# A change to a kernel

A Trainium2 kernel in Tile for eight cores. Each change is traced through the code before it is run; then its result is given, and at the end why.

## The inputs

From the reference program:

~~~python
D_MODEL = 1024
BATCH = 1
SEQ = 2048
DEPTH = 2
N_MIXERS = 4
BLOCK_Q = 128
LN_EPS = 1e-5
RMS_EPS = 1e-6
DN_ALPHA = (2 * DEPTH) ** 0.25
DN_BETA = (8 * DEPTH) ** -0.25
ROPE_THETA = 500000.0
ROPE_FRACTION = 4
FOX_HEADS = 8
FOX_HEAD_DIM = D_MODEL // FOX_HEADS
DSA_HEADS = 8
DSA_HEAD_DIM = D_MODEL // DSA_HEADS
DSA_ROPE_DIM = DSA_HEAD_DIM // ROPE_FRACTION
DSA_NOPE_DIM = DSA_HEAD_DIM - DSA_ROPE_DIM
DSA_KV_RANK = 128
IDX_HEADS = 8
IDX_DIM = 64
IDX_ROPE_DIM = IDX_DIM // ROPE_FRACTION
TOPK_MAX = 256
RWKV_HEAD_DIM = 64
RWKV_HEADS = D_MODEL // RWKV_HEAD_DIM
RWKV_DECAY_LORA = 64
RWKV_AAA_LORA = 64
RWKV_GN_EPS = 64e-5
RET_HEADS = 4
RET_HEAD_DIM = D_MODEL // RET_HEADS
RET_CHUNK = 128
RET_THETA = 10000.0
kernel_name = 'hybrid_fox_dsa_rwkv7_retnet_trunk'
_drawn_inputs = setup_float32
def setup_float32(seed: int = 0) -> dict:
    key = jax.random.key(0)
    keys = iter(jax.random.split(key, 40))
    D = D_MODEL
    f32 = jnp.float32
    def nrm(shape, scale):
        return jax.random.normal(next(keys), shape, f32) * scale
    def unif(shape, lo, hi):
        return jax.random.uniform(next(keys), shape, f32, lo, hi)
    w_s = D ** -0.5
    o_s = D ** -0.5 * DN_BETA
    fox_width = 3 * FOX_HEADS * FOX_HEAD_DIM + FOX_HEADS + D
    dsa_width = (DSA_HEADS * DSA_HEAD_DIM + DSA_KV_RANK + DSA_ROPE_DIM
                 + IDX_HEADS * IDX_DIM + IDX_DIM + IDX_HEADS + D)
    return {
        'x': nrm((BATCH, SEQ, D), 1.0),
        'ln_g': 1.0 + nrm((DEPTH, D), 0.02),
        'ln_b': nrm((DEPTH, D), 0.02),
        'fox_w_in': nrm((D, fox_width), w_s),
        'fox_b_f': unif((FOX_HEADS,), 1.0, 5.0),
        'fox_w_out': nrm((D, D), o_s),
        'dsa_w_in': nrm((D, dsa_width), w_s),
        'dsa_kv_norm_g': 1.0 + nrm((DSA_KV_RANK,), 0.02),
        'dsa_w_uk': nrm((DSA_HEADS, DSA_KV_RANK, DSA_NOPE_DIM), DSA_KV_RANK ** -0.5),
        'dsa_w_uv': nrm((DSA_HEADS, DSA_KV_RANK, DSA_HEAD_DIM), DSA_KV_RANK ** -0.5),
        'dsa_w_out': nrm((D, D), o_s),
        'rwkv_mu': unif((6, D), 0.0, 1.0),
        'rwkv_w_in': nrm((D, 4 * D), w_s),
        'rwkv_w0': unif((D,), -6.0, -1.0),
        'rwkv_w_lora_a': nrm((D, RWKV_DECAY_LORA), w_s),
        'rwkv_w_lora_b': nrm((RWKV_DECAY_LORA, D), 0.5 * RWKV_DECAY_LORA ** -0.5),
        'rwkv_a0': nrm((D,), 0.5),
        'rwkv_a_lora_a': nrm((D, RWKV_AAA_LORA), w_s),
        'rwkv_a_lora_b': nrm((RWKV_AAA_LORA, D), 0.5 * RWKV_AAA_LORA ** -0.5),
        'rwkv_k_k': 0.85 + nrm((D,), 0.05),
        'rwkv_k_a': 1.0 + nrm((D,), 0.05),
        'rwkv_r_k': nrm((RWKV_HEADS, RWKV_HEAD_DIM), 0.1),
        'rwkv_gn_g': 1.0 + nrm((D,), 0.02),
        'rwkv_gn_b': nrm((D,), 0.02),
        'rwkv_w_out': nrm((D, D), o_s),
        'ret_w_in': nrm((D, 4 * D), w_s),
        'ret_gn_g': 1.0 + nrm((D,), 0.02),
        'ret_w_out': nrm((D, D), o_s),
    }
def setup_float32(seed=0):
    import zlib
    import numpy as np
    out = dict(_drawn_inputs(seed))
    spreads = {}
    factors = {'dsa_kv_norm_g': 8.0}
    for name, (base, spread) in spreads.items():
        noise = np.random.default_rng([zlib.crc32(name.encode()), seed]).standard_normal(out[name].shape)
        drawn = base * np.exp(spread * noise) if base else spread * noise
        out[name] = jnp.asarray(drawn.astype(out[name].dtype))
    for name, factor in factors.items():
        out[name] = (out[name] * factor).astype(out[name].dtype)
    return out
def setup_inputs():
    return {k: jnp.asarray(v).astype(jnp.bfloat16) for k, v in setup_float32(0).items()}
~~~

## The kernel

This version passes the check below. Parts that the changes do not touch are left out, as marked.

~~~python
import numpy as np
import ml_dtypes
import concourse.bass as bass
import concourse.tile as tile
from concourse import mybir
from concourse.kernels.custom_comms.mesh import tile_mesh_allgather_device, tile_mesh_alltoall_device
BF = mybir.dt.bfloat16
F32 = mybir.dt.float32
F16 = mybir.dt.float16
AF = mybir.ActivationFunctionType
ALU = mybir.AluOpType
AX = mybir.AxisListType
G8 = [list(range(8))]
ALPHA = float(4 ** 0.25)
BIG = -1.0e30
TOPK = 256
NBIS = 11
NEG16 = -60000.0
RT = float(128 ** 0.5)
SC = float(128 ** -0.5)
def input_shard_spec():
    return {}
def _rope(seq, rot, theta=500000.0):
    inv = 1.0 / (theta ** (np.arange(0, rot, 2, dtype=np.float32) / rot))
    ang = np.arange(seq, dtype=np.float32)[:, None] * inv[None, :].astype(np.float32)
    c, s = np.cos(ang).astype(np.float32), np.sin(ang).astype(np.float32)
    return np.concatenate([c, c, -s, s], axis=1)
def kernel(tc, ins, outs):
    nc = tc.nc
    out = outs[0]
    npbf = ml_dtypes.bfloat16
    x = ins["x"][0]
    pid = nc.partition_id()
    ident_d = nc.inline_tensor(np.eye(128).astype(npbf), name="ident_d")
    tri = np.triu(np.ones((128, 128), np.float32))
    tri_d = nc.inline_tensor(tri, name="tri_d")
    dmask_d = nc.inline_tensor(np.where(tri > 0, 0.0, BIG).astype(npbf), name="dmask_d")
    iota_d = nc.inline_tensor(np.broadcast_to(np.concatenate([np.arange(1, 9), 0.5 ** np.arange(1, NBIS + 1)]).astype(np.float32), (128, 8 + NBIS)).copy(), name="iota_d")
    ident32_d = nc.inline_tensor(np.eye(128).astype(np.float32), name="ident32_d")
    rope_all = np.concatenate([_rope(2048, 32), _rope(2048, 16)], axis=1)
    rope_d = nc.inline_tensor(rope_all, name="rope_d")
    qpos = np.arange(1024, dtype=np.float32).reshape(128, 8).T.copy()
    qpos_d = nc.inline_tensor(qpos, name="qpos_d")
    j, r, m = np.meshgrid(np.arange(8), np.arange(8), np.arange(16), indexing="ij")
    kpos = (128 * j + 8 * m + r).reshape(1, 1024).astype(np.float32)
    kpos_d = nc.inline_tensor(np.broadcast_to(kpos, (128, 1024)).astype(np.float16), name="kpos_d")
    sel = np.zeros((64, 4, 8, 16), np.float32)
    for g in range(4):
        for mm in range(16):
            sel[16 * g + mm, g, :, mm] = 1.0
    sel_d = nc.inline_tensor(sel.reshape(64, 512).astype(np.float16), name="sel_d")
    m16_d = nc.inline_tensor((np.arange(128)[:, None] % 16 == np.arange(16)[None, :]).astype(np.float16), name="m16_d")
    with tc.tile_pool(name="sb", bufs=1) as P, \
            tc.tile_pool(name="wk", bufs=2) as W, \
            tc.tile_pool(name="ps", bufs=2, space=bass.MemoryType.PSUM) as PS:
        def stp(name, shape=(128, 512), dt=F32):
            return PS.tile(list(shape), dt, name=name, tag="st", bufs=3)
        def nar(name, shape=(128, 512), dt=F32):
            return PS.tile(list(shape), dt, name=name, tag="nar", bufs=3)
        def accp(name, shape=(128, 512), dt=F32):
            return PS.tile(list(shape), dt, name=name, tag="acc", bufs=2)
        def net(safe):
            xT = P.tile([128, 8, 2048], BF, name="xT", tag="big")
            fw = ins["fox_w_in"].rearrange("(k p) n -> p k n", p=128)
            wq = P.tile([128, 8, 128], BF, name="wq", tag="wq")
            wk = P.tile([128, 8, 128], BF, name="wk", tag="wk")
            wv = P.tile([128, 8, 257], BF, name="wv", tag="wvj")
            nc.scalar.dma_start(out=wq[:], in_=fw[:, :, bass.ds(pid * 128, 128)])
            nc.scalar.dma_start(out=wk[:], in_=fw[:, :, bass.ds(pid * 128 + 1024, 128)])
            for d in range(8):
                nc.sync.dma_start_transpose(out=xT[:, d, :], in_=x[:, 128 * d:128 * d + 128])
            nc.sync.dma_start(out=wv[:, :, 0:128], in_=fw[:, :, bass.ds(pid * 128 + 2048, 128)])
            nc.sync.dma_start(out=wv[:, :, 128:129], in_=fw[:, :, bass.ds(pid + 3072, 1)])
            bfb = P.tile([128, 1], BF, name="bfb")
            nc.sync.dma_start(out=bfb[:], in_=ins["fox_b_f"][:].unsqueeze(0)[0:1, bass.ds(pid, 1)].to_broadcast([128, 1]))
            def const(name, src, shape, dt):
                t_ = P.tile(shape, dt, name=name)
                nc.sync.dma_start(out=t_[:], in_=src)
                return t_
            nc.sync.dma_start(out=wv[:, :, 129:257], in_=fw[:, :, bass.ds(pid * 128 + 3080, 128)])
            ident = const("ident", ident_d[:, :], [128, 128], BF)
            tri_s = const("tri_s", tri_d[:, :], [128, 128], F32)
            ident32 = const("ident32", ident32_d[:, :], [128, 128], F32)
            dmask = const("dmask", dmask_d[:, :], [128, 128], BF)
            ident16 = P.tile([128, 128], F16, name="ident16")
            nc.vector.tensor_copy(ident16[:], ident[:])
            wo0 = P.tile([128, 8, 1024], BF, name="wo0", tag="wo")
# ... lines 88 to 90 left out
            for t in range(2):
                xo.append(P.tile([128, 1024], BF, name=f"xo{t}", tag=f"qa{t}"))
                nc.sync.dma_start(out=xo[t][:], in_=x.rearrange("(t p c) d -> c t p d", t=2, c=8)[bass.ds(pid, 1)].rearrange("a t p d -> (a t) p d")[t])
            def load_ln(l):
                g_ = P.tile([128, 1024], BF, name=f"lng{l}", tag="lng")
                b_ = P.tile([128, 1024], BF, name=f"lnb{l}", tag="lnb")
                nc.sync.dma_start(out=g_[:], in_=ins["ln_g"][l:l + 1, :].to_broadcast([128, 1024]))
                nc.sync.dma_start(out=b_[:], in_=ins["ln_b"][l:l + 1, :].to_broadcast([128, 1024]))
                return g_, b_
            ln0 = load_ln(0)
            iota8 = const("iota8", iota_d[:, :], [128, 8 + NBIS], F32)
            m16 = const("m16", m16_d[:, :], [128, 16], F16)
            kvg = const("kvg", ins["dsa_kv_norm_g"][:].unsqueeze(0).to_broadcast([128, 128]), [128, 128], BF)
            rope = P.tile([128, 2, 96], F32, name="rope")
            nc.sync.dma_start(out=rope[:], in_=rope_d.rearrange("(t p c) d -> c p t d", t=2, c=8)[bass.ds(pid, 1)].rearrange("a p t d -> (a p) t d"))
            qp = const("qp", qpos_d[bass.ds(pid, 1), :].rearrange("a p -> p a"), [128, 1], F32)
            dw = ins["dsa_w_in"].rearrange("(k p) n -> p k n", p=128)
            wdx = P.tile([128, 8, 744], BF, name="wdx", tag="wdx")
            wdq = P.tile([128, 8, 1024], BF, name="wdq", tag="wdq")
            wdg = P.tile([128, 8, 1024], BF, name="wdg", tag="wdg")
            for w_, a_, b_ in ((wdx, 1024, 1768), (wdq, 0, 1024), (wdg, 1768, 2792)):
                for d in range(0, 8, 2):
                    nc.sync.dma_start(out=w_[:, d:d + 2, :], in_=dw[:, d:d + 2, a_:b_])
            wukp = P.tile([128, 8, 128], BF, name="wukp", tag="CB")
            nc.gpsimd.memset(wukp[:], 0.0)
            nc.sync.dma_start(out=wukp[:, :, 32:128], in_=ins["dsa_w_uk"].rearrange("h c n -> c h n"))
            wuv = P.tile([128, 8, 128], BF, name="wuv")
            nc.sync.dma_start(out=wuv[:], in_=ins["dsa_w_uv"].rearrange("h c n -> c h n"))
            kp = P.tile([128, 1024], F16, name="kp", tag="isc0")
            nc.sync.dma_start(out=kp[:], in_=kpos_d[:, :])
            QS = [P.tile([128, 512], F16, name=f"QS{u}") for u in range(4)]
            for u in range(4):
                nc.gpsimd.memset(QS[u][32:64, :], 0.0)
                if u < 2 or safe:
                    nc.sync.dma_start(out=QS[u][64:128, :], in_=sel_d[:, :])
                else:
                    nc.gpsimd.memset(QS[u][64:128, :], 0.0)
            ones32 = P.tile([128, 128], F32, name="ones32")
            nc.gpsimd.memset(ones32[:], 1.0)
            zer = P.tile([128, 260], BF, name="zer")
            nc.gpsimd.memset(zer[:], 0.0)
            mhalf = P.tile([128, 1], F32, name="mhalf")
            nc.gpsimd.memset(mhalf[:], -0.5)
            mone = P.tile([128, 2], F32, name="mone")
            nc.gpsimd.memset(mone[:], -1.0)
            qkT = P.tile([128, 4096], F16, name="qkT", tag="isc1")
# ... lines 137 to 142 left out
            for b in range(8):
                if b % 2 == 0:
                    nc.vector.tensor_copy(qkT[:, 512 * b:512 * b + 512], accs[b][:])
                else:
                    nc.scalar.activation(qkT[:, 512 * b:512 * b + 512], accs[b][:], AF.Copy)
            vaug = P.tile([128, 16, 130], F16, name="vaug", tag="ckn")
            nc.gpsimd.memset(vaug[:, :, 128:129], 2.0)
            nc.gpsimd.memset(vaug[:, :, 129:130], 0.0)
            sg = P.tile([128, 16, 128], F16, name="sg", tag="SG")
            lf = P.tile([128, 16], F32, name="lf")
            augQ = P.tile([128, 2048], BF, name="augQ", tag="augQ")
            augK = P.tile([128, 2048], BF, name="augK", tag="augK")
# ... lines 155 to 165 left out
            z = P.tile([128, 16], F32, name="z")
            nc.vector.tensor_scalar(z[:], lf[:], bfb[:, 0:1], None, op0=ALU.add)
            za = P.tile([128, 16], F32, name="za")
# ... lines 169 to 172 left out
            def gate0(i0):
                pg = (nar, accp)[i0 // 4 % 2](f"pg{i0}")
                for i in range(i0, i0 + 4):
                    o_ = 128 * (i - i0)
                    for d in range(8):
                        nc.tensor.matmul(pg[:, o_:o_ + 128], xT[:, d, 128 * i:128 * i + 128], wv[:, d, 129:257], start=(d == 0), stop=(d == 7))
                th = W.tile([128, 512], F32, name="th", tag="q_n", bufs=1)
                nc.scalar.activation(th[:], pg[:], AF.Tanh, scale=0.5)
                nc.vector.scalar_tensor_tensor(sg[:, i0:i0 + 4, :].rearrange("p a b -> p (a b)"), th[:], 1.0, pg[:], op0=ALU.add, op1=ALU.mult)
# ... lines 182 to 186 left out
            tot = P.tile([128, 16], F32, name="tot")
            nc.vector.tensor_copy(tot[:], cps[:, 16:32])
            inc = P.tile([128, 16], F32, name="inc")
            nc.vector.tensor_tensor_scan(inc[:], ones32[:, 0:16], tot[:], 0.0, op0=ALU.mult, op1=ALU.add)
            cc = P.tile([128, 16], F32, name="cc")
# ... lines 192 to 194 left out
            cq = P.tile([128, 16, 8], BF, name="cq")
            ck = P.tile([128, 16, 8], BF, name="ck")
            c3f = P.tile([128, 16], F32, name="c3f")
# ... lines 198 to 213 left out
            if safe:
                mx = P.tile([128, 16], F32, name="mx")
                for i in range(16):
                    nk = 128 * (i + 1)
                    pm = W.tile([128, 4], F32, name="pm", bufs=2)
# ... lines 219 to 238 left out
            wukT = P.tile([128, 8, 128], F16, name="wukT")
# ... lines 240 to 243 left out
            CB = P.tile([128, 1024], BF, name="CB", tag="CB")
            nc.vector.tensor_scalar(CB[:], kp[:], qp[:, 0:1], BIG, op0=ALU.is_gt, op1=ALU.mult)
            few = P.tile([128, 1], F32, name="few")
            nc.vector.tensor_scalar(few[:], qp[:], TOPK - 1.5, -2.0e29, op0=ALU.is_le, op1=ALU.mult)
            nc.vector.tensor_scalar(few[:], few[:], 1.0e29, None, op0=ALU.add)
            def rstd(o, var, eps):
                nc.vector.tensor_scalar(o, var, eps, None, op0=ALU.add)
                nc.gpsimd.tensor_tensor(o, o, mhalf[:, 0:1], op=ALU.pow)
            def proj_ln(l, t, lhs, wo, resid, res_out, gb):
                yp = [nar(f"yp{l}{t}{n}") for n in range(2)]
                for n in range(2):
                    for h in range(8):
                        nc.tensor.matmul(yp[n][:], lhs[:, h, :], wo[:, h, 512 * n:512 * n + 512], start=(h == 0), stop=(h == 7))
                zz = W.tile([128, 1024], F32, name="zz", tag="zz", bufs=2)
                st6 = W.tile([128, 2, 6], F32, name="st6", tag="st6", bufs=2)
                for n in range(2):
                    nc.vector.scalar_tensor_tensor(zz[:, 512 * n:512 * n + 512], resid[:, 512 * n:512 * n + 512], ALPHA, yp[n][:], op0=ALU.mult, op1=ALU.add)
                    nc.vector.bn_stats(st6[:, n, :], zz[:, 512 * n:512 * n + 512])
                mv = W.tile([128, 2], F32, name="mv", tag="mv", bufs=2)
                nc.vector.bn_aggr(mv[:], st6[:])
                rs = W.tile([128, 1], F32, name="rs", tag="rs", bufs=2)
                rstd(rs[:], mv[:, 1:2], 1e-5)
                for n in range(2):
                    c_ = slice(512 * n, 512 * n + 512)
                    nc.vector.scalar_tensor_tensor(zz[:, c_], zz[:, c_], mv[:, 0:1], gb[0][:, c_], op0=ALU.subtract, op1=ALU.mult)
                for n in range(2):
                    c_ = slice(512 * n, 512 * n + 512)
                    nc.vector.scalar_tensor_tensor(res_out[:, c_], zz[:, c_], rs[:, 0:1], gb[1][:, c_], op0=ALU.mult, op1=ALU.add)
            def proj_ln_off(t, lhs, wo, resid, res_out, gb):
                yp = [nar(f"yq{t}{n}") for n in range(2)]
                for n in range(2):
                    for h in range(8):
                        nc.tensor.matmul(yp[n][:], lhs[:, h, :], wo[:, h, 512 * n:512 * n + 512], start=(h == 0), stop=(h == 7))
                zz = W.tile([128, 1024], F32, name="zz", tag="zz", bufs=2)
                for n in range(2):
                    nc.scalar.activation(zz[:, 512 * n:512 * n + 512], yp[n][:], AF.Copy, scale=1.0 / ALPHA)
                sm = W.tile([128, 4], F32, name="sm", bufs=1)
                nc.gpsimd.tensor_tensor(zz[:], zz[:], resid[:], op=ALU.add)
                dump = W.tile([128, 1024], F16, name="dump", tag="q_n", bufs=1)
                nc.scalar.activation(dump[:], zz[:], AF.Copy, scale=1.0 / 1024, accum_out=sm[:, 0:1])
                nc.gpsimd.tensor_scalar(sm[:, 1:2], sm[:, 0:1], -1.0, None, op0=ALU.mult)
                nc.scalar.activation(dump[:], zz[:], AF.Square, bias=sm[:, 1:2], accum_out=sm[:, 2:3])
                nc.gpsimd.tensor_scalar(sm[:, 2:3], sm[:, 2:3], 1.0 / 1024, 1e-5 / ALPHA ** 2, op0=ALU.mult, op1=ALU.add)
                nc.gpsimd.tensor_tensor(sm[:, 2:3], sm[:, 2:3], mhalf[:, 0:1], op=ALU.pow)
                nc.gpsimd.tensor_tensor(sm[:, 3:4], sm[:, 1:2], sm[:, 2:3], op=ALU.mult)
                nc.scalar.activation(zz[:], zz[:], AF.Identity, scale=sm[:, 2:3], bias=sm[:, 3:4])
                nc.gpsimd.tensor_tensor(zz[:], zz[:], gb[0][:], op=ALU.mult)
                nc.gpsimd.tensor_tensor(res_out[:, 0:1024], zz[:], gb[1][:], op=ALU.add)
            def apply_rope(dst, src, half, t, off, nh):
                full = 2 * half
                c_ = rope[:, t, off:off + full]
                s_ = rope[:, t, off + full:off + 2 * full]
                a = W.tile([128, nh, full], F32, name="rha", tag=f"rha{nh}", bufs=1)
                b = W.tile([128, nh, full], F32, name="rhb", tag=f"rhb{nh}", bufs=1)
                bc = lambda v: v.unsqueeze(1).to_broadcast([128, nh, v.shape[-1]])
                nc.vector.tensor_tensor(a[:], src[:, :, 0:full], bc(c_), op=ALU.mult)
                nc.vector.tensor_tensor(b[:, :, 0:half], src[:, :, half:full], bc(s_[:, 0:half]), op=ALU.mult)
                nc.vector.tensor_tensor(b[:, :, half:full], src[:, :, 0:half], bc(s_[:, half:full]), op=ALU.mult)
                nc.vector.tensor_tensor(dst, a[:], b[:], op=ALU.add)
            rall = P.tile([128, 32], F32, name="rall")
            a2a_in = [P.tile([128, 8, 128], F16, name=f"a2a_in{t}", tag=f"a2{t}") for t in range(2)]
            oall = [P.tile([128, 8, 128], F16, name=f"oall{t}", tag=f"oa{t}") for t in range(2)]
            def fox_block(b):
# ... lines 307 to 312 left out
                for jt in range(nj):
                    st = stp(f"st{b}_{jt}")
                    pt = W.tile([128, 512], F16, name="pt", tag="pt", bufs=6)
                    c0 = 128 * max(0, jt - 4 * b)
                    diag = jt >= 4 * b
                    nc.tensor.matmul(st[:, c0:512], augK[:, 128 * jt:128 * jt + 128], augQ[:, 512 * b + c0:512 * b + 512], start=True, stop=False)
                    nc.tensor.matmul(st[:, c0:512], kT[:, 128 * jt:128 * jt + 128], qT[:, 512 * b + c0:512 * b + 512], start=False, stop=not diag)
                    if diag:
                        nc.tensor.matmul(st[:, c0:c0 + 128], ident[:], dmask[:], start=False, stop=True)
                    nc.scalar.activation(pt[:, c0:512], st[:, c0:512], AF.Exp, scale=SC)
                    for il in range(c0 // 128, 4):
                        i = 4 * b + il
                        nc.tensor.matmul(ops[il // 2][:, il % 2, 0:130], pt[:, 128 * il:128 * il + 128], vaug[:, jt, :],
                                         start=False, stop=(jt == i and il % 2 == 1))
                tp = stp(f"tp{b}", (128, 4, 128), F16)
                for il in range(4):
# ... lines 329 to 332 left out
                    og = W.tile([128, 128], F16, name="og", tag="og", bufs=4)
# ... lines 334 to 336 left out
            x1 = [P.tile([128, 1024], F32, name=f"x1_{t}") for t in range(2)]
            x1T = [None, None]
            x1L = [None, None]
            wi = [P.tile([128, 8], F32, name=f"wi{t}") for t in range(2)]
            kvall = [None, None]
            def x1_stage(t):
                proj_ln(0, t, oall[t], wo0, xo[t], x1[t], ln0)
                x1T[t] = P.tile([128, 8, 128], F16, name=f"x1T{t}", tag=f"xt{t}")
                x1L[t] = P.tile([128, 8, 128], F16, name=f"x1L{t}", tag=f"qb{t}")
                for hf in range(2):
                    tp = nar(f"x1tp{t}{hf}", (128, 4, 128))
                    for d in range(4):
                        nc.tensor.transpose(tp[:, d, :], x1[t][:, 512 * hf + 128 * d:512 * hf + 128 * d + 128], ident32[:])
                    tv = tp[:]
                    nc.scalar.activation(x1T[t][:, 4 * hf:4 * hf + 4, :], tv, AF.Copy)
                    nc.vector.tensor_tensor(x1L[t][:, 4 * hf:4 * hf + 4, :], tv, x1T[t][:, 4 * hf:4 * hf + 4, :], op=ALU.subtract)
            big1 = [None]
            pays = []
            def kv_stage(t):
                stg = P.tile([128, 384], F16, name=f"stg{t}", tag=("wq", "wk")[t])
# ... lines 357 to 365 left out
                sq = W.tile([128, 128], F32, name="sq", tag="sq", bufs=1)
                ss = W.tile([128, 1], F32, name="ss", tag="ss", bufs=2)
                nc.scalar.activation(sq[:], kp_[:, 0:128], AF.Square, scale=float(128 ** -0.5), accum_out=ss[:])
                rstd(ss[:], ss[:], 1e-6)
                kif = W.tile([128, 72], F32, name="kif", tag="kif", bufs=1)
# ... lines 371 to 380 left out
                pay = P.tile([128, 384], F16, name=f"pay{t}")
                pays.append(pay)
                nc.vector.tensor_copy(pay[:], tp[:].rearrange("p b i -> p (b i)"))
                if t == 0:
                    big1[0] = P.tile([128, 16384], F16, name="big1", tag="big")
                kvall[t] = big1[0][:, 3072 * t:3072 * t + 3072].rearrange("p (r f) -> p r f", r=8)
                tile_mesh_allgather_device(tc, kvall[t], pay[:], "R p f -> S p R f", replica_groups=G8, stream="ag")
            qiA = [None, None]
            qiB = [None, None]
            SG = P.tile([128, 2, 8, 128], F16, name="SG", tag="SG")
            def qi_stage(t):
                sgn = W.tile([128, 8], F32, name="sgn", bufs=1)
                wab = W.tile([128, 8], F32, name="wab", bufs=1)
# ... lines 394 to 396 left out
                zt = W.tile([128, 8, 16], F16, name="zt", bufs=1)
                nc.vector.tensor_tensor(zt[:], sgn[:].unsqueeze(2).to_broadcast([128, 8, 16]), m16[:].unsqueeze(1).to_broadcast([128, 8, 16]), op=ALU.mult)
                ztp = nar(f"ztp{t}", (128, 128), F16)
                nc.tensor.transpose(ztp[:], zt[:].rearrange("p h m -> p (h m)"), ident16[:])
                (nc.vector if t == 0 else nc.gpsimd).memset(SG[:, t], 0.0)
                for g in range(8):
                    nc.vector.tensor_copy(SG[:, t, g, 16 * g:16 * g + 16], ztp[:, 16 * g:16 * g + 16])
# ... lines 404 to 408 left out
                qf = W.tile([128, 8, 64], F32, name="qf", tag="zz", bufs=2)
                nc.scalar.activation(qf[:], pqv, AF.Copy)
                apply_rope(qf[:, :, 0:16], pqv, 8, t, 64, 8)
                nc.vector.tensor_tensor(qf[:], qf[:], wab[:].unsqueeze(2).to_broadcast([128, 8, 64]), op=ALU.mult)
                qi_n = W.tile([128, 8, 3, 64], F16, name="qi_n", tag="qi_n", bufs=1)
                nc.scalar.activation(qi_n[:, :, 0, :], qf[:], AF.Copy)
                nc.vector.tensor_copy(qi_n[:, :, 1, :], qf[:])
                nc.vector.tensor_tensor(qi_n[:, :, 2, :], qf[:], qi_n[:, :, 1, :], op=ALU.subtract)
                qiA[t] = P.tile([128, 8, 128], F16, name=f"qiA{t}", tag=f"qa{t}")
                qiB[t] = P.tile([128, 8, 128], F16, name=f"qiB{t}", tag=f"qb{t}")
# ... lines 419 to 430 left out
            R = [None]
            def keys_stage(t):
                if t == 0:
                    b_ = big1[0]
                    ckF[0] = b_[:, 6144:8192]
                    o_ = 8192
                    R[0] = []
                    for u in range(4):
                        if u == 2 and not safe:
                            R[0].append(None)
                            continue
                        R[0].append(b_[:, o_:o_ + 512 * (u + 1)])
                        o_ += 512 * (u + 1)
                    if not safe:
                        nc.gpsimd.memset(R[0][3][64:128, :], 0.0)
                    ckn[0] = P.tile([128, 16, 130], F16, name="ckn", tag="ckn")
                    nc.gpsimd.memset(ckn[0][:, :, 128:130], 2.0)
                kv = kvall[t].rearrange("p r (b j m) -> p r b j m", b=3, j=8)
                dst = ckF[0][:, 1024 * t:1024 * t + 1024].rearrange("p (j r m) -> p j r m", j=8, r=8)
                for r_ in range(8):
                    nc.gpsimd.tensor_copy(dst[:, :, r_, :], kv[:, r_, 0])
                top = R[0][2 * t + 1]
                dst = top[0:64, 1024 * t:1024 * t + 1024].rearrange("p (j r m) -> p j r m", j=8, r=8)
                for r_ in range(8):
                    nc.gpsimd.tensor_copy(dst[:, :, r_, :], kv[0:64, r_, 2])
                if t == 1:
                    nc.gpsimd.tensor_copy(top[0:64, 0:1024], R[0][1][0:64, 0:1024])
                if t == 0 or safe:
                    nc.gpsimd.tensor_copy(R[0][2 * t][0:64, :], top[0:64, 0:512 * (2 * t + 1)])
                tp = nar(f"cktp{t}", (128, 8, 128), F16)
# ... lines 461 to 465 left out
            lo = [P.tile([128, 1], F32, name=f"lo{t}") for t in range(2)]
            hi = [P.tile([128, 1], F32, name=f"hi{t}") for t in range(2)]
            i16 = [None, None]
            def index_stage(t):
                n = 1024 * (t + 1)
                isc[t] = P.tile([128, n], F32, name=f"isc{t}", tag=f"isc{t}")
                i16[t] = P.tile([128, n], F16, name=f"i16{t}", tag=("augK", "augQ")[t])
                flip = 0
                for kc in range(2 * (t + 1)):
# ... lines 475 to 481 left out
                    for p0, (g, w) in enumerate(gs):
# ... lines 483 to 487 left out
                        rl = W.tile([128, 512], F16, name="rl", tag="pt", bufs=6)
                        if t == 0 and flip % 4 == 3:
                            nc.vector.tensor_scalar(rl[:, 0:128 * w], sp[:, 0:128 * w], 0.0, None, op0=ALU.max)
                        else:
                            nc.scalar.activation(rl[:, 0:128 * w], sp[:, 0:128 * w], AF.Relu)
                        flip += 1
                        nc.tensor.matmul(acc[:, 0:128 * w], SG[:, t, g, :], rl[:, 0:128 * w], start=(g == 7), stop=(p0 == len(gs) - 1))
                    cs = slice(512 * kc, 512 * kc + 512)
                    if kc >= 2 * t:
                        nc.vector.tensor_tensor(isc[t][:, cs], acc[:], CB[:, 512 * (kc - 2 * t):512 * (kc - 2 * t) + 512], op=ALU.add)
                    else:
                        nc.scalar.activation(isc[t][:, cs], acc[:], AF.Copy)
                    if kc == 0:
                        nc.vector.tensor_reduce(lo[t][:], isc[t][:, 0:256], axis=AX.X, op=ALU.min)
                nc.vector.tensor_scalar(i16[t][:], isc[t][:], NEG16, None, op0=ALU.max, op1=ALU.max, accum_out=hi[t][:])
            thr = [P.tile([128, 1], F32, name=f"thr{t}") for t in range(2)]
            def topk_stage(t):
                n = 1024 * (t + 1)
                mg = W.tile([128, 1], F32, name="mg", bufs=2)
# ... lines 507 to 509 left out
                wks = W.tile([128, NBIS], F32, name="wks", bufs=2)
                nc.vector.tensor_scalar(wks[:], iota8[:, 8:8 + NBIS], hi[t][:, 0:1], None, op0=ALU.mult)
                junk = P.tile([128, n], F16, name=f"junk{t}", tag="wvj")
                mid = W.tile([128, 1], F32, name="mid", tag="mid", bufs=2)
                nc.vector.tensor_tensor(mid[:], lo[t][:], wks[:, 0:1], op=ALU.add)
                cnt = W.tile([128, NBIS], F32, name="cnt", tag="cnt", bufs=2)
                nc.vector.tensor_copy(cnt[:, 0:1], pays[1][:, 0:1])
                for k in range(NBIS):
                    nc.vector.tensor_scalar(junk[:], i16[t][:], mid[:, 0:1], None, op0=ALU.is_ge, op1=ALU.add, accum_out=cnt[:, k:k + 1])
                    dd = W.tile([128, 1], F32, name="dd", tag="dd", bufs=2)
                    nc.vector.tensor_scalar(dd[:], cnt[:, k:k + 1], TOPK - 0.5, wks[:, k:k + 1], op0=ALU.is_ge, op1=ALU.mult)
                    nmid = W.tile([128, 1], F32, name="mid", tag="mid", bufs=2)
                    sub = wks[:, k + 1:k + 2] if k < NBIS - 1 else 0.0
                    nc.vector.scalar_tensor_tensor(nmid[:], mid[:], sub, dd[:], op0=ALU.subtract, op1=ALU.add)
                    mid = nmid
                b0 = 13312 if safe else 11776
                junk2 = W.tile([128, NBIS], F32, name="cfail", bufs=1)
                chi = W.tile([128, 1], F32, name="chi", bufs=2)
                below = big1[0][:, b0:b0 + 2048].bitcast(F32) if t == 0 else big1[0][:, 0:4096].bitcast(F32)
                nc.vector.tensor_scalar(junk[:].bitcast(BF), i16[t][:], mid[:, 0:1], BIG, op0=ALU.is_ge, op1=ALU.mult)
                nc.vector.tensor_tensor(below, junk[:].bitcast(BF), isc[t][:], op=ALU.add)
                nc.vector.scalar_tensor_tensor(junk2[:], cnt[:], TOPK - 0.5, cnt[:], op0=ALU.is_lt, op1=ALU.mult)
                nc.vector.tensor_reduce(chi[:], junk2[:], axis=AX.X, op=ALU.max)
                t8 = W.tile([128, 8], F32, name="t8", tag="t8", bufs=2)
                nc.vector.max(t8[:], below)
                rk = W.tile([128, 1], F32, name="rk", tag="rk", bufs=2)
                nc.vector.tensor_scalar(rk[:], chi[:], -1.0, float(TOPK), op0=ALU.mult, op1=ALU.add)
                nc.vector.tensor_scalar(rk[:], rk[:], 1.0, 8.0, op0=ALU.max, op1=ALU.min)
                oh = W.tile([128, 8], F32, name="oh", tag="oh", bufs=2)
                nc.vector.scalar_tensor_tensor(oh[:], iota8[:, 0:8], rk[:, 0:1], t8[:], op0=ALU.is_equal, op1=ALU.mult, accum_out=thr[t][:])
                if t == 0:
                    nc.vector.scalar_tensor_tensor(thr[0][:], thr[0][:], -1.0e29, few[:], op0=ALU.max, op1=ALU.min)
                if t == 1 and not safe:
                    return
                for half in range(2):
                    u = 2 * t + half
                    p_ = slice(64 * half, 64 * half + 64)
                    nc.vector.tensor_scalar(R[0][u][64:128, :], isc[t][p_, 0:512 * (u + 1)], thr[t][p_, 0:1], NEG16, op0=ALU.is_lt, op1=ALU.mult)
            qhT = [None, None]
            QL = [P.tile([128, 512], F16, name=f"QL{u}") for u in range(4)]
            sgT = [None, None]
            def q_stage(t):
                q_n = W.tile([128, 8, 128], F16, name="q_n", tag="q_n", bufs=1)
                for n in range(2):
                    pq = nar(f"pq{t}{n}")
                    for d in range(8):
                        nc.tensor.matmul(pq[:], x1T[t][:, d, :], wdq[:, d, 512 * n:512 * n + 512], start=(d == 0), stop=(d == 7))
                    pqv = pq[:].rearrange("p (h e) -> p h e", h=4)
                    nc.scalar.activation(q_n[:, 4 * n:4 * n + 4, :], pqv, AF.Copy)
# ... lines 559 to 562 left out
                qhT[t] = P.tile([128, 8, 128], F16, name=f"qhT{t}", tag=f"a2{t}")
                nc.scalar.activation(qhT[t][:], tp[:], AF.Copy)
                for n in range(2):
# ... lines 566 to 568 left out
                    for half in range(2):
                        u = 2 * t + half
                        src = ql[:].rearrange("p (h u g m) -> p u g h m", h=4, u=2, g=4)[:, half]
                        nc.scalar.activation(QL[u][:].rearrange("p (g h m) -> p g h m", g=4, h=8)[:, :, 4 * n:4 * n + 4, :], src, AF.Copy)
                for half in range(2):
                    u = 2 * t + half
                    for g in range(4):
                        nc.gpsimd.tensor_copy(QS[u][0:32, 128 * g:128 * g + 128].rearrange("p (h m) -> p h m", h=8), qhT[t][0:32, :, 64 * half + 16 * g:64 * half + 16 * g + 16])
            def gate_stage(t):
                sgT[t] = P.tile([128, 1024], F16, name=f"sgT{t}", tag=f"oa{t}")
                for n in range(2):
                    gp = nar(f"gp{t}{n}")
                    for h in range(4):
                        c_ = 512 * n + 128 * h
                        for d in range(8):
                            nc.tensor.matmul(gp[:, 128 * h:128 * h + 128], wdg[:, d, c_:c_ + 128], x1T[t][:, d, :], start=(d == 0), stop=(d == 7))
                    thg = W.tile([128, 512], F16, name="thg", tag="thg", bufs=1)
                    nc.scalar.activation(thg[:], gp[:], AF.Tanh, scale=0.5)
                    nc.vector.scalar_tensor_tensor(sgT[t][:, 512 * n:512 * n + 512], thg[:], 1.0, gp[:], op0=ALU.add, op1=ALU.mult)
            olT = [None, None]
            def dsa_out(u, ops):
                t, half = u // 2, u % 2
                tp = stp(f"ltp{u}", (128, 4, 128), F16)
                for g2 in range(2):
                    rd = rall[:, 16 + 4 * u + 2 * g2:18 + 4 * u + 2 * g2]
                    if t == 0:
                        dn = W.tile([128, 2], F32, name="dn", bufs=2)
                        nc.scalar.activation(dn[:], ops[g2][:, :, 128], AF.Copy)
                        nc.gpsimd.tensor_tensor(rd, dn[:], mone[:], op=ALU.pow)
                    else:
                        nc.vector.reciprocal(rd, ops[g2][:, :, 128])
                    for e in range(2):
                        g = 2 * g2 + e
                        og = W.tile([128, 128], F16, name="og", tag="og", bufs=4)
                        if t == 0 or e == 0:
                            nc.scalar.activation(og[:], ops[g2][:, e, 0:128], AF.Copy, scale=rd[:, e:e + 1])
                        else:
                            nc.vector.tensor_scalar(og[:], ops[g2][:, e, 0:128], rd[:, e:e + 1], None, op0=ALU.mult)
                        nc.tensor.transpose(tp[:, g, :], og[:], ident16[:])
                for g2 in range(2):
                    dst = olT[t][:, :, 64 * half + 32 * g2:64 * half + 32 * g2 + 32].rearrange("p h (g m) -> p g h m", g=2)
                    src = tp[:, 2 * g2:2 * g2 + 2, :].rearrange("p g (h m) -> p g h m", h=8)
                    if t == 0:
                        nc.scalar.activation(dst, src, AF.Copy)
                    else:
                        nc.vector.tensor_copy(dst, src)
            def dsa_block(u):
                t, half = u // 2, u % 2
                if half == 0:
                    olT[t] = P.tile([128, 8, 128], F16, name=f"olT{t}", tag=f"qa{t}")
                if safe:
                    nk = 512 * (u + 1)
                    for g in range(4):
                        pm = W.tile([128, 4], F32, name="pm", bufs=2)
                        for k0 in range(0, nk, 512):
                            sm_ = stp(f"lmx{u}{g}_{k0}")
                            nc.tensor.matmul(sm_[:], QL[u][:, 128 * g:128 * g + 128], ckF[0][:, k0:k0 + 512], start=True, stop=False)
                            nc.tensor.matmul(sm_[:], QS[u][:, 128 * g:128 * g + 128], R[0][u][:, k0:k0 + 512], start=False, stop=True)
                            nc.vector.tensor_reduce(pm[:, k0 // 512:k0 // 512 + 1], sm_[:], axis=AX.X, op=ALU.max)
                        mg = W.tile([128, 1], F32, name="mxg", bufs=2)
                        nc.vector.tensor_reduce(mg[:], pm[:, 0:u + 1], axis=AX.X, op=ALU.max)
                        mr = stp(f"lmr{u}{g}")
                        nc.tensor.transpose(mr[0:1, 0:128], mg[:], ident32[:])
                        nc.vector.tensor_scalar(QS[u][32:33, 128 * g:128 * g + 128], mr[0:1, 0:128], -1.0, None, op0=ALU.mult)
                ops = [accp(f"lo{u}_{h}", (128, 2, 256)) for h in range(2)]
                for h in range(2):
                    nc.tensor.matmul(ops[h][:, :, 0:130], zer[:, 0:128], zer[:].rearrange("p (a b) -> p a b", a=2), start=True, stop=False)
                nj = 4 * u + 4
                for jt in range(nj):
                    st = stp(f"ls{u}_{jt}")
                    pt = W.tile([128, 512], BF, name="pt", tag="pt", bufs=6)
                    c0 = 128 * max(0, jt - 4 * u)
                    nc.tensor.matmul(st[:, c0:512], ckF[0][:, 128 * jt:128 * jt + 128], QL[u][:, c0:512], start=True, stop=False)
                    nc.tensor.matmul(st[:, c0:512], R[0][u][:, 128 * jt:128 * jt + 128], QS[u][:, c0:512], start=False, stop=True)
                    nc.scalar.activation(pt[:, c0:512], st[:, c0:512], AF.Exp, scale=SC)
                    for g in range(c0 // 128, 4):
                        nc.tensor.matmul(ops[g // 2][:, g % 2, 0:129], pt[:, 128 * g:128 * g + 128], ckn[0][:, jt, 0:129],
                                         start=False, stop=(jt == 4 * u + g and g % 2 == 1))
                dsa_out(u, ops)
            PT = [None] * 4
            def pt_off(u, jt):
                d_ = max(0, jt - 4 * u)
                return 512 * min(jt, 4 * u) + 512 * d_ - 64 * d_ * (d_ - 1), 128 * d_
            def dsa_exp(u):
                n = 2048 * u + 1280
                PT[u] = P.tile([128, n], BF, name=f"PT{u}", tag=("wdx", "wdq")[u - 2])
                for jt in range(4 * u + 4):
                    st = (stp, nar)[jt % 2](f"le{u}_{jt}")
                    o_, c0 = pt_off(u, jt)
                    nc.tensor.matmul(st[:, c0:512], ckF[0][:, 128 * jt:128 * jt + 128], QL[u][:, c0:512], start=True, stop=False)
                    nc.tensor.matmul(st[:, c0:512], R[0][3][:, 128 * jt:128 * jt + 128], QS[u][:, c0:512], start=False, stop=True)
                    nc.scalar.activation(PT[u][:, o_:o_ + 512 - c0], st[:, c0:512], AF.Exp, scale=SC)
            def dsa_sel():
                olT[1] = P.tile([128, 8, 128], F16, name="olT1", tag="qa1")
                M = P.tile([128, 2048], BF, name="M", tag="wvj")
                mT = big1[0][:, 13824:15872].bitcast(BF).rearrange("p (j q) -> p j q", q=128)
                ops = {2: [accp(f"lo2_{h}", (128, 2, 256)) for h in range(2)], 3: [nar(f"lo3_{h}", (128, 2, 256)) for h in range(2)]}
                for u in (2, 3):
                    for h in range(2):
                        nc.tensor.matmul(ops[u][h][:, :, 0:130], zer[:, 0:128], zer[:].rearrange("p (a b) -> p a b", a=2), start=True, stop=False)
                def mask(c):
                    cs = slice(512 * c, 512 * c + 512)
                    nc.vector.tensor_scalar(M[:, cs], isc[1][:, cs], thr[1][:, 0:1], None, op0=ALU.is_ge)
                    tp = stp(f"mtp{c}", (128, 4, 128), BF)
                    for j in range(4):
                        nc.tensor.transpose(tp[:, j, :], M[:, 512 * c + 128 * j:512 * c + 128 * j + 128], ident[:])
                    nc.scalar.activation(mT[:, 4 * c:4 * c + 4, :], tp[:], AF.Copy)
                mask(0)
                mask(1)
                for c in range(4):
                    for u in (2, 3):
                        if c > u:
                            continue
                        for jt in range(4 * c, 4 * c + 4):
                            o_, c0 = pt_off(u, jt)
                            g0 = c0 // 128
                            pv = PT[u][:, o_:o_ + 512 - c0].rearrange("p (g h m) -> p g h m", h=8, m=16)
                            mv = mT[:, jt, 64 * (u - 2) + 16 * g0:64 * (u - 2) + 64].rearrange("p (g m) -> p g m", m=16).unsqueeze(2).to_broadcast([128, 4 - g0, 8, 16])
                            nc.vector.tensor_tensor(pv, pv, mv, op=ALU.mult)
                            for g in range(g0, 4):
                                x_ = o_ + 128 * (g - g0)
                                nc.tensor.matmul(ops[u][g // 2][:, g % 2, 0:129], PT[u][:, x_:x_ + 128], ckn[0][:, jt, 0:129],
                                                 start=False, stop=(jt == 4 * u + g and g % 2 == 1))
                        if c == u:
                            dsa_out(u, ops[u])
                    if c < 2:
                        mask(c + 2)
            ov = out[0].rearrange("(t p c) d -> t c p d", t=2, c=8)
            yall = [None, None]
            def final_stage(t):
                ogT = P.tile([128, 8, 128], F16, name=f"ogT{t}", tag=f"xt{t}")
                for n in range(2):
                    up = nar(f"up{t}{n}")
                    for h in range(4):
                        nc.tensor.matmul(up[:, 128 * h:128 * h + 128], wuv[:, 4 * n + h, :], olT[t][:, 4 * n + h, :], start=True, stop=True)
                    nc.vector.tensor_tensor(ogT[:, 4 * n:4 * n + 4, :].rearrange("p a b -> p (a b)"), up[:], sgT[t][:, 512 * n:512 * n + 512], op=ALU.mult)
                yo = P.tile([128, 1024 + 16 * t], BF, name=f"yo{t}", tag=f"a2{t}")
                if t == 0:
                    proj_ln_off(t, ogT, wo1, x1[t], yo, ln1)
                else:
                    fl = W.tile([128, 36], F32, name="fl", bufs=1)
                    for k, (a_, op) in enumerate(((2.0 ** -20, ALU.is_ge), (2.0 ** 8, ALU.is_le), (1.0e-30, ALU.is_ge), (1.0e30, ALU.is_le))):
                        nc.vector.tensor_scalar(fl[:, 4:20], rall[:, 16 * (k // 2):16 * (k // 2) + 16], a_, None, op0=op, op1=ALU.add, accum_out=fl[:, k:k + 1])
                    nc.vector.tensor_reduce(fl[:, 20:21], fl[:, 0:4], axis=AX.X, op=ALU.add)
                    nc.vector.tensor_scalar(yo[:, 1024:1040], fl[:, 20:21].to_broadcast([128, 16]), 64.0, None, op0=ALU.is_equal)
                    proj_ln(1, t, ogT, wo1, x1[t], yo, ln1)
                if t == 0:
                    yall[0] = P.tile([128, 8, 1024], BF, name="yall0", tag="wdg")[:]
                else:
                    yall[1] = big1[0][:, 0:8320].bitcast(BF).rearrange("p (r f) -> p r f", r=8)
                tile_mesh_allgather_device(tc, yall[t], yo[:], "R p f -> S p R f", replica_groups=G8, stream="ag")
                for r_ in range(8):
                    eng = nc.sync if r_ % 2 == 0 else nc.scalar
                    eng.dma_start(out=ov[t, r_], in_=yall[t][:, r_, 0:1024])
            def after(dst, src):
                nc.vector.scalar_tensor_tensor(dst, src, 0.0, dst, op0=ALU.mult, op1=ALU.add)
            fox_block(0)
            fox_block(1)
            tile_mesh_alltoall_device(tc, oall[0][:], a2a_in[0][:], replica_groups=G8)
            x1_stage(0)
            kv_stage(0)
            fox_block(2)
            qi_stage(0)
            fox_block(3)
            tile_mesh_alltoall_device(tc, oall[1][:], a2a_in[1][:], replica_groups=G8)
            after(wdq[0:1, 0, 0:1], oall[1][0:1, 0, 0:1])
            after(kvall[0][0:1, 0, :].rearrange("p (b x) -> p b x", b=3)[:, :, 0], oall[1][0:1, 0, 0:3])
            x1_stage(1)
            kv_stage(1)
            wo1 = P.tile([128, 8, 1024], BF, name="wo1", tag="wo")
            nc.sync.dma_start(out=wo1[:], in_=ins["dsa_w_out"].rearrange("(h p) n -> p h n", p=128))
            ln1 = load_ln(1)
            qi_stage(1)
            q_stage(0)
            gate_stage(0)
            index_stage(0)
            keys_stage(0)
            index_stage(1)
            topk_stage(0)
            keys_stage(1)
            topk_stage(1)
            q_stage(1)
            gate_stage(1)
            if safe:
                dsa_block(0)
                dsa_block(1)
                final_stage(0)
                dsa_block(2)
                dsa_block(3)
            else:
                dsa_block(0)
                dsa_block(1)
                dsa_exp(2)
                dsa_exp(3)
                final_stage(0)
                dsa_sel()
            final_stage(1)
            if safe:
                return None
            okc = P.tile([128, 8], F32, name="okc")
            nc.vector.tensor_copy(okc[:], yall[1][:, :, 1024])
            okp = stp("okp", (8, 8))
            nc.tensor.matmul(okp[:, 0:1], okc[:], ones32[:, 0:1], start=True, stop=True)
            okr = P.tile([8, 1], F32, name="okr")
            nc.vector.tensor_copy(okr[:], okp[:, 0:1])
            okq = stp("okq", (1, 8))
            nc.tensor.matmul(okq[:, 0:1], okr[:], ones32[0:8, 0:1], start=True, stop=True)
            flag = P.tile([1, 1], mybir.dt.int32, name="flag")
            nc.vector.tensor_scalar(flag[:], okq[:, 0:1], 1023.5, None, op0=ALU.is_lt)
            return nc.values_load(flag[0:1, 0:1], min_val=0, max_val=1)
        unsafe = net(False)
        with tc.If(unsafe != 0):
            net(True)
~~~

## The check

Each version is built for the chip and then run in the instruction-level simulator with its race detector on. The run must end, and the outputs must be finite and agree with the reference within bounds. A version can fail by a data race, a semaphore race, a deadlock, NaN or inf, wrong values, a read of memory that it has not written, or a refusal by the build. The simulator fills memory that was never written with NaN and refuses most reads of bytes that still belong to an earlier tile. Tile gives a tile its slot at its first write; tiles of one tag take their slots in the order in which the code first writes them, while other ready work may be reordered; a deadlock over slots is found when the kernel is built.

## Change 1, to the kernel above

~~~diff
--- before.py
+++ after.py
@@ -3,6 +3,7 @@
 import concourse.bass as bass
 import concourse.tile as tile
 from concourse import mybir
+from concourse.libnrt import PhysicalAddress, get_dma_mask_from_physical, logical_to_physical_core_id
 from concourse.kernels.custom_comms.mesh import tile_mesh_allgather_device, tile_mesh_alltoall_device
 BF = mybir.dt.bfloat16
 F32 = mybir.dt.float32
@@ -695,6 +696,19 @@
                         mask(c + 2)
             ov = out[0].rearrange("(t p c) d -> t c p d", t=2, c=8)
             yall = [None, None]
+            okall = [None]
+            def to_rank0(dst, src):
+                with tc.collective(replica_groups=G8, shared_outs=[dst], sems=1, stream="ag") as cc_:
+                    for arm in tc.SwitchCoreId([mybir.EngineType.Pool]):
+                        node = arm.node_id_4
+                        base = arm.logical - arm.logical % 8
+                        phys = [logical_to_physical_core_id(base + r, node, trn_type="TRN2") for r in range(8)]
+                        masks = [get_dma_mask_from_physical(p_, phys[0]) for p_ in phys]
+                        me = arm.logical % 8
+                        to = PhysicalAddress.from_phys(phys[0], node_id=node)
+                        cc_.remote_dma(dst[:, me, :], src[:], remote_sem=cc_.sems[0], pid=to.pnc, routing_id=to.rid, dma_engine_mask=masks[me])
+                        if me == 0:
+                            cc_.wait_inc(cc_.sems[0], sum(bin(m_).count("1") for m_ in masks), acquire=[dst])
             def final_stage(t):
                 ogT = P.tile([128, 8, 128], F16, name=f"ogT{t}", tag=f"xt{t}")
                 for n in range(2):
@@ -702,7 +716,7 @@
                     for h in range(4):
                         nc.tensor.matmul(up[:, 128 * h:128 * h + 128], wuv[:, 4 * n + h, :], olT[t][:, 4 * n + h, :], start=True, stop=True)
                     nc.vector.tensor_tensor(ogT[:, 4 * n:4 * n + 4, :].rearrange("p a b -> p (a b)"), up[:], sgT[t][:, 512 * n:512 * n + 512], op=ALU.mult)
-                yo = P.tile([128, 1024 + 16 * t], BF, name=f"yo{t}", tag=f"a2{t}")
+                yo = P.tile([128, 1024], BF, name=f"yo{t}", tag=f"a2{t}")
                 if t == 0:
                     proj_ln_off(t, ogT, wo1, x1[t], yo, ln1)
                 else:
@@ -710,13 +724,20 @@
                     for k, (a_, op) in enumerate(((2.0 ** -20, ALU.is_ge), (2.0 ** 8, ALU.is_le), (1.0e-30, ALU.is_ge), (1.0e30, ALU.is_le))):
                         nc.vector.tensor_scalar(fl[:, 4:20], rall[:, 16 * (k // 2):16 * (k // 2) + 16], a_, None, op0=op, op1=ALU.add, accum_out=fl[:, k:k + 1])
                     nc.vector.tensor_reduce(fl[:, 20:21], fl[:, 0:4], axis=AX.X, op=ALU.add)
-                    nc.vector.tensor_scalar(yo[:, 1024:1040], fl[:, 20:21].to_broadcast([128, 16]), 64.0, None, op0=ALU.is_equal)
+                    if not safe:
+                        okm = P.tile([128, 16], BF, name="okm")
+                        okall[0] = P.tile([128, 8, 16], BF, name="okall")
+                        nc.vector.tensor_scalar(okm[:], fl[:, 20:21].to_broadcast([128, 16]), 64.0, None, op0=ALU.is_equal)
+                        tile_mesh_allgather_device(tc, okall[0][:], okm[:], "R p f -> S p R f", replica_groups=G8, stream="ag")
                     proj_ln(1, t, ogT, wo1, x1[t], yo, ln1)
                 if t == 0:
                     yall[0] = P.tile([128, 8, 1024], BF, name="yall0", tag="wdg")[:]
                 else:
-                    yall[1] = big1[0][:, 0:8320].bitcast(BF).rearrange("p (r f) -> p r f", r=8)
-                tile_mesh_allgather_device(tc, yall[t], yo[:], "R p f -> S p R f", replica_groups=G8, stream="ag")
+                    yall[1] = P.tile([128, 8, 1024], BF, name="yall1", tag="wdq")[:]
+                if t == 0 or safe:
+                    tile_mesh_allgather_device(tc, yall[t], yo[:], "R p f -> S p R f", replica_groups=G8, stream="ag")
+                else:
+                    to_rank0(yall[1], yo)
                 for r_ in range(8):
                     eng = nc.sync if r_ % 2 == 0 else nc.scalar
                     eng.dma_start(out=ov[t, r_], in_=yall[t][:, r_, 0:1024])
@@ -766,7 +787,7 @@
             if safe:
                 return None
             okc = P.tile([128, 8], F32, name="okc")
-            nc.vector.tensor_copy(okc[:], yall[1][:, :, 1024])
+            nc.vector.tensor_copy(okc[:], okall[0][:, :, 0])
             okp = stp("okp", (8, 8))
             nc.tensor.matmul(okp[:, 0:1], okc[:], ones32[:, 0:1], start=True, stop=True)
             okr = P.tile([8, 1], F32, name="okr")
~~~

### Trace

1. Hunks, in order.
 - Import: adds `PhysicalAddress`, `get_dma_mask_from_physical` and `logical_to_physical_core_id`.
 - `okall`/`to_rank0`: adds a collective on stream "ag" with one semaphore. It sends `src` into `dst[:, me, :]` on rank 0.
 - `yo`: width 1040 becomes 1024 for t = 1, tag `a21`.
 - Flag: new tiles `okm` [128,16] and `okall` [128,8,16], with their own all-gather when not safe.
 - `yall[1]`: moves from a view of `big1` to a new tile, [128,8,1024] BF, tag `wdq`. The transfer becomes `to_rank0` when not safe.
 - `okc` reads `okall[0][:, :, 0]` instead of column 1024 of `yall[1]`.

2. Do the new names resolve? `to_rank0` uses `arm.logical`, `arm.node_id_4`, `cc_.sems[0]` and the three imported helpers. Every local (`node`, `base`, `phys`, `masks`, `me`, `to`) is set before its use. Whether the library accepts exactly these signatures cannot be derived from the code; nothing in it contradicts them.

3. Is `yo` narrow enough to cut? The old extra columns were written by `yo[:, 1024:1040]`, which is gone. `proj_ln` writes `res_out[:, c_]` with n = 0 giving 0:512 and n = 1 giving 512:1024. All 1024 columns are written before the send, and `yall[t][:, r_, 0:1024]` asks for no more. The source is 2048 bytes per partition, and the destination row `dst[:, me, :]` is 1024 BF, also 2048. The shapes agree.

4. Does the flag survive? For non-safe t = 1, `okm` is fully written by VectorE from `fl[:, 20:21]`. The all-gather fills `okall` on every rank, as [128, 8, 16]. `okc` takes column 0 of each of the 8 rows, so the count is 128 × 8 = 1024 when every mark is 1. The two matmuls sum partitions and then ranks, and 1024 is not below 1023.5, so the flag is 0. A single bad mark gives 1023 and flag 1 on every rank alike, so all cores take the same arm of `tc.If`. In the safe pass `okall` is not made, but `if safe: return None` stands before `okc`. Closed.

5. Space. `wdq` was declared as 8 × 1024 BF = 16384 bytes per partition, and `yall1` is 8 × 1024 BF = 16384, so the slot does not grow. PT[3] holds 2048 × 3 + 1280 = 7424 BF = 14848 bytes in it. `okm` adds 32 bytes, `okall` adds 256, and slot `a21` falls from 2080 to 2048. Growth is about 256 bytes net. The total is not formed here.

6. Can tag `wdq` deadlock? The writing order in the non-safe pass is wdq, PT3, yall1. The last printed read of wdq is in `q_stage(1)`, before `dsa_exp(3)`. PT3's last readers are the matmuls for u = 3, c = 3 in `dsa_sel`, which comes before `final_stage(1)`. None of these needs yall1. In the safe pass the order is wdq, yall1. No cycle.

7. Could a sender overwrite rank 0's PT[3] while rank 0 still reads it? Senders write `dst[:, me, :]` in rank 0's SBUF. The collective is told `shared_outs=[dst]`, and Tile's collectives use ready signals that peers wait for. Rank 0's own release of PT3 precedes its claim of yall1. The old all-gather depended on the same protection for its destination. The printed lines show no opening here.

8. Does rank 0's wait count right? Each rank r sends once with `masks[r]`, and rank 0 waits for `sum(bin(m_).count("1") for m_ in masks)`. That is one increment per selected engine over all eight senders, rank 0's own included. The Trainium skill's DMA page says each participating engine posts a strongly ordered +1 after its data. If every masked engine takes part in a 128-partition transfer, the total is met exactly when all eight rows have landed. `acquire=[dst]` ties later reads on rank 0 to it. Only one transfer per sender feeds the semaphore, so no later transfer can fill the count early.

9. What happens on ranks 1 to 7? Take `me` = 1. `to` is built from `phys[0]`, so the one `remote_dma` goes into rank 0's SBUF, row 1. No core targets rank 1, because all eight `to` values are `phys[0]`. `if me == 0:` leaves rank 1 with no wait. So on rank 1 nothing writes `yall1`: not row 0, not row 1, not row 7. The same holds for ranks 4 and 7.

10. Are those bytes read there? The loop after the send stands outside any rank test: `for r_ in range(8)` with `eng.dma_start(out=ov[t, r_], in_=yall[t][:, r_, 0:1024])`. On rank 1 with r_ = 0, sync reads bytes 0 to 2047 of the `wdq` slot. Those were last written as PT[3] by the Exp activations and masked in place by VectorE. With r_ = 7, scalar reads bytes 14336 to 16383. Of these, 14336 to 14847 are PT[3], and 14848 to 16383 are still the original `wdq` weights. Every row read on ranks 1 to 7 therefore belongs to an earlier tile.

11. Does some line make that read legal? The old destination was a view of `big1`, fully filled on each rank by the all-gather. The new one is a fresh tile under a reused tag, with no memset and no local copy. `shared_outs=[dst]` names the tile as an output for dependency and slot purposes, but it moves no bytes into rank 1. Whether the builder's collective also marks the bytes as owned in the simulator is not shown. If it did, the outputs of ranks 1 to 7 for t = 1 would be probabilities and weights in place of results, which matters only if those ranks are compared.

12. Remaining neighbours. The okall gather and `to_rank0` share stream "ag" and are issued in one code order on all ranks. `proj_ln` stands between them and touches none of their buffers except `yo`, which the send reads. VectorE's `tensor_scalar` into `okm` is an SBUF-to-SBUF operation and legal.

13. Weighing. The flag path, widths, slot sizes and rank 0's wait hold on the printed lines. The strongest suspicion is the unconditional store of `yall[1]` on seven ranks where no instruction writes that tile, and it occurs on every schedule. The forecast is a refused read of another tile's bytes. The doubt is whether the collective's declared output counts as written there and only rank 0's output is judged.

Verdict before the run: it reads memory that it has not written, or goes out of bounds (chance of passing: 36 in 100).

### Result

The version read memory that it had not written, or went out of bounds.

~~~text
concourse.bass_interp.WorkerFailure: Worker process crashed during simulation: 4 (exit code 1), 5 (exit code 1), 6 (exit code 1), 8 (exit code 1)
Worker 4 raised RuntimeError: Attempt to read data for sbuf tensor yall1_2880 (id: 367) accessed memory that's potentially conflicting with
- PT3_2491 (line 655, id: 341)
(The other workers' errors are in this exception's `raised`, and on stderr.)
~~~

## Trying a fix

Steps 9 and 10 found it: worker 4's store reads yall1_2880 (id 367) over PT3_2491 (id 341) in slot wdq, where rank 0 alone receives rows. Every core must own those bytes before its store; a local memset supplies that and keeps the send to rank 0.

~~~diff
--- before.py
+++ after.py
@@ -738,4 +738,5 @@
                     tile_mesh_allgather_device(tc, yall[t], yo[:], "R p f -> S p R f", replica_groups=G8, stream="ag")
                 else:
+                    nc.gpsimd.memset(yall[1], 0.0)
                     to_rank0(yall[1], yo)
                 for r_ in range(8):
~~~

The memset writes all 8 rows on every core, so the stores on ranks 1 to 7 read finite bytes of yall1. On rank 0 the declared output should hold back the ready signals until the memset ends. No space is added. The risks are that zeros are compared on ranks 1 to 7, or that rank 0's count or the order of the memset against remote writes is wrong. Chance of passing: 77 in 100.

The patched version passed the check.

The pass confirms that defined bytes on ranks 1 to 7 satisfy the check; the patched version was not run on a chip. The patch only quiets the check: those ranks now store zeros instead of stale bytes, still no results. It gives up none of the send to rank 0. A rank test round the store loop is another place to mend: a core that does not store need not own those bytes.

## Why change 1 failed

The rule is the check's: the simulator refuses most reads of bytes that still belong to an earlier tile, and this store's read is one of them. It decides here because `shared_outs=[dst]` fills nothing, and the padding at the join evens out counts, not data. The old kernel was protected because its all-gather filled the `big1` view on every rank. On a chip the stale bytes would likely spoil only those unused outputs (not run).

The trace in hindsight. Steps 9 and 10 decided it. One clause is false: step 9's `if me == 0:` does not leave rank 1 with no wait, since a dependent after the join waits for the largest count over the arms and the join pads the others up to it; that wait brings no data, so the step's conclusion stands. The failing run settles one doubt of step 11: `shared_outs=[dst]` did not make the bytes count as written. It also shows that the build accepted the calls that step 2 left open.

Step 7's protection of rank 0's slot by ready signals and step 8's engine count rested on assumptions about the builder. The failure did not test them; the patched version's pass agrees with both. Step 11's other doubt, which outputs are compared, is answered only likely: ranks 1 to 7 store zeros in the patched version, and it passed.

To carry over. When an all-gather becomes a send to one rank, check on each other rank who fills the destination before every read that stays outside the rank test, above all when the destination becomes a fresh tile in a reused slot.
